# A change to a kernel

A Trainium2 kernel in raw Bass. Each change is traced through the code before it is run; then its result is given, and at the end why.

## The inputs

From the reference program:

~~~python
D_MODEL = 1024
BATCH = 1
SEQ = 256
DEPTH = 2
DEC_BATCH = 8
DEC_SEQ = 1
PAST_LEN = 2048
PAGE_SIZE = 128
MIX_DIM = 2 * D_MODEL
RWKV_DIM = MIX_DIM // 2
RWKV_HEAD = 64
RWKV_HEADS = RWKV_DIM // RWKV_HEAD
DECAY_LORA = 64
AAA_LORA = 64
GATE_LORA = 160
RWKV_PROJ = 3 * RWKV_DIM + DECAY_LORA + AAA_LORA + GATE_LORA
RWKV_GN_EPS = 64e-5
SC_DIM = MIX_DIM // 4
SC_WIDTH = 3
SC_PROJ = 3 * SC_DIM
SSM_DIM = MIX_DIM // 4
SSM_HEADDIM = 64
SSM_HEADS = SSM_DIM // SSM_HEADDIM
SSM_GROUPS = 2
SSM_STATE = 128
SSM_CONV = 4
SSM_CONV_DIM = SSM_DIM + 2 * SSM_GROUPS * SSM_STATE
SSM_PROJ = SSM_DIM + SSM_CONV_DIM + SSM_HEADS
SSD_CHUNK = 128
IN_COLS = RWKV_PROJ + SC_PROJ + SSM_PROJ
D_FF = 2816
NORM_EPS = 1e-6
kernel_name = 'hymba_rwkv7_shortconv_mamba2_macaron_step'
~~~

The reference program's inputs, by name, type and shape:

~~~text
x_prompt: float32 [1, 256, 1024]
x_sample: float32 [8, 1, 1024]
state_rwkv_shift: float32 [2, 8, 3360]
state_rwkv_wkv: float32 [2, 8, 16, 64, 64]
state_sc_buf: float32 [2, 8, 2, 512]
state_ssm_conv: float32 [2, 8, 3, 1024]
state_ssm: float32 [2, 8, 8, 64, 128]
norm_ffn1: float32 [2, 1024]
ffn1_w_in: float32 [2, 1024, 5632]
ffn1_w_out: float32 [2, 2816, 1024]
norm_mix: float32 [2, 1024]
w_in: float32 [2, 1024, 6440]
rwkv_mu: float32 [2, 3360]
rwkv_w0: float32 [2, 1024]
rwkv_w2: float32 [2, 64, 1024]
rwkv_a0: float32 [2, 1024]
rwkv_a2: float32 [2, 64, 1024]
rwkv_g2: float32 [2, 160, 1024]
rwkv_k_k: float32 [2, 1024]
rwkv_k_a: float32 [2, 1024]
rwkv_r_k: float32 [2, 16, 64]
rwkv_ln_w: float32 [2, 1024]
rwkv_ln_b: float32 [2, 1024]
sc_conv_w: float32 [2, 3, 512]
sc_norm: float32 [2, 512]
ssm_conv_w: float32 [2, 4, 1024]
ssm_conv_b: float32 [2, 1024]
ssm_dt_bias: float32 [2, 8]
ssm_A_log: float32 [2, 8]
ssm_D: float32 [2, 8]
ssm_norm: float32 [2, 512]
w_out: float32 [2, 2048, 1024]
norm_ffn2: float32 [2, 1024]
ffn2_w_in: float32 [2, 1024, 5632]
ffn2_w_out: float32 [2, 2816, 1024]
norm_final: float32 [1024]
~~~

## The kernel

This version passes the check below. Parts that the changes do not touch are left out, as marked.

~~~python
from contextlib import ExitStack
import numpy as np
import concourse.bass as bass
from concourse import mybir
F32 = mybir.dt.float32
F32R = mybir.dt.float32r
ALU = mybir.AluOpType
ACT = mybir.ActivationFunctionType
AX = mybir.AxisListType
P = 128
D = 1024
T = 256
NS = 8
N = T + NS
DEPTH = 2
KT = D // P
FF = 2816
FT = FF // P
HS = 64
RT = 8
# ... lines 21 to 28 left out
C = 64
NCH = T // C
# ... lines 31 to 37 left out
ROWS_B = (("sc_conv_w", 12), ("sc_norm", 4), ("ssm_conv_w", 32), ("ssm_conv_b", 8), ("ssm_norm", 4))
COL = {}
# ... lines 40 to 45 left out
def shape_constants():
    i = np.arange(P)
    same = (i[:, None] // C) == (i[None, :] // C)
    parts = {}
    parts["ident"] = np.eye(P)
# ... lines 51 to 61 stand in the diff
                                   np.where(i[None, :] >= i[:, None], 0.0, -1e30)], 1)
    one = np.zeros((P, 8, P))
    pair = np.zeros((P, 4, P))
    for h in range(8):
        one[h, h] = 1.0
        pair[h, h // 2, (h % 2) * HS:(h % 2 + 1) * HS] = 1.0
    parts["row8"] = one.reshape(P, -1)
    parts["pair8"] = pair.reshape(P, -1)
    parts["scan"] = np.tile((np.arange(C + 1) > 0) * 1.0, NCH)[None, :].repeat(P, 0)
    at, where = 0, {}
# ... lines 72 to 75 left out
CONST_WHERE = shape_constants()[1]
class Stage:
    def __init__(self, nc, tag):
        self.nc, self.tag, self.ctx, self.sems, self.named = nc, tag, ExitStack(), [], {}
    def __enter__(self):
        return self
    def sem(self, name):
        s = self.ctx.enter_context(self.nc.semaphore(f"{self.tag}_{name}"))
        self.sems.append(s)
        return s
    def s(self, name):
        if name not in self.named:
            self.named[name] = self.sem(name)
        return self.named[name]
    def sb(self, name, shape, dt=F32):
        return self.ctx.enter_context(self.nc.sbuf_tensor(f"{self.tag}_{name}", shape, dt))
# ... lines 92 to 99 left out
class Stream:
# ... lines 101 to 123 left out
        for (k, c0, w), src in self.pieces[p]:
# ... lines 125 to 143 left out
    def product(self, pe, n, out, x_hi, x_lo, start=True, stop=True):
        _, _, w, k = self.halves[n]
        pe.wait_ge(self.hi_ready, n + 1)
        pe.wait_ge(self.lo_ready[n % 2], n // 2 + 1)
        s = n % self.RING
        for j in range(k):
            pe.matmul(out, self.hi[:, s, j, 0:w], x_hi[:, j], start=start and j == 0, stop=False)
            pe.matmul(out, self.hi[:, s, j, 0:w], x_lo[:, j], start=False, stop=False)
            mm = pe.matmul(out, self.lo[:, s, j, 0:w], x_hi[:, j], start=False, stop=stop and j == k - 1)
        mm.then_inc(self.used, 1)
class Env:
    def const(self, name):
        at, n = CONST_WHERE[name]
        return self.cst[:, at:at + n]
# ... lines 158 to 198 left out
def ffn_stage(nc, env, layer, tag, gain, w_in, w_out):
    with Stage(nc, tag) as st:
        KP = FT // 2
# ... lines 202 to 214 left out
        ws = Stream(st, KP, pieces, halves)
# ... lines 216 to 222 left out
        IN = 2 * FT
        OUT = len(halves)
        with nc.Block() as block:
# ... lines 226 to 258 left out
            def _(dve):
# ... lines 260 to 281 left out
                for mt in range(KT):
                    c, off = mt // 2, mt % 2
# ... lines 284 to 291 left out
            def _(pe):
# ... lines 293 to 301 left out
                for n in range(IN, OUT):
                    c, kh, off = (n - IN) // 4, (n - IN) // 2 % 2, n % 2
                    mt = 2 * c + off
# ... lines 305 to 308 left out
def load_stage(nc, env, d):
    with Stage(nc, "load") as st:
        xp = st.sb("x_rows", [P, 2, D])
        xs = st.sb("x_sample_rows", [NS, D])
# ... lines 313 to 338 left out
def vector_stage(nc, env, layer, d):
    with Stage(nc, "vec") as st:
# ... lines 341 to 344 left out
        zeroed, landed = st.sem("rows_zeroed"), st.sem("rows_landed")
# ... lines 346 to 348 left out
        for which, group in ((0, ROWS_A), (1, ROWS_B)):
            for name, n in group:
                src = d[name][layer]
                at = COL[name] - which * P
                if name in ("rwkv_r_k", "sc_conv_w", "ssm_conv_w"):
                    src = src.rearrange("a b -> (a b)")
# ... lines 355 to 364 left out
        ps = env.ps
        nb = sum(n for _, n in ROWS_B)
# ... lines 367 to 420 left out
        ps = env.ps
# ... lines 422 to 484 left out
        ws = Stream(st, KT, pieces, halves)
# ... lines 486 to 489 left out
        zeroed, prev_in, act_read = st.sem("zeroed"), st.sem("prev_in"), st.sem("act_read")
        last_in, shifted, mu_done = st.sem("last_in"), st.sem("shifted"), st.sem("shift_mu_done")
        H = len(halves)
        ps = env.ps
# ... lines 494 to 576 left out
def short_mixers_stage(nc, env, mix, layer, d):
    with Stage(nc, "ssm") as st:
        s, ps = st.s, env.ps
        ident, ones, mean = env.const("ident"), env.const("ones"), env.const("mean")
# ... lines 581 to 587 left out
        one_row, cum = st.sb("one_row", [8, T]), st.sb("cum", [8, T])
        das = st.sb("dt_sample", [8, 2 * NS])
        tok = st.sb("tok_cum_dt", [P, 4, 8])
# ... lines 591 to 605 left out
        with nc.Block() as block:
# ... lines 607 to 628 left out
            def _(pool):
# ... lines 630 to 633 left out
                for m in range(4):
                    dec = spread[:, m, 0:NS].unsqueeze(2).to_broadcast([P, NS, P])
                    pool.tensor_tensor(hst[:, m], hst[:, m], dec, ALU.mult).then_inc(s("hst_decayed"), 1)
            @block.scalar
            def _(act):
# ... lines 639 to 665 left out
                for g in range(2):
                    act.wait_ge(s("ssm_ms"), g + 1)
                    act.wait_ge(s("sc_inv"), 1)
                    act.activation(root[:, g], ps[:, 4 + g, 0:N], ACT.Sqrt, bias=env.eps[:, 0:1],
                                   scale=D / 256).then_inc(s("ssm_root"), 1)
# ... lines 671 to 694 left out
                dve.tensor_copy(tok[:], ps[:, 4, 0:32].rearrange("p (a h) -> p a h", a=4)).then_inc(s("tok_in"), 1)
# ... lines 696 to 818 left out
            def _(pe):
# ... lines 820 to 898 left out
                for q in range(7):
                    if q >= 4:
                        pe.wait_ge(s("shift_rows_done"), q - 3)
                    for i in range(4 * q, min(4 * q + 4, XT)):
                        mm = pe.transpose(ps[0:9, 4 + q % 4, (i % 4) * P:(i % 4 + 1) * P], mix.last[:, i], ident)
                    mm.then_inc(s("shift_ps"), 1)
# ... lines 905 to 913 stand in the diff
        x_added = st.sem("x_added")
        with nc.Block() as block:
            @block.sync
            def _(sp):
                for p in range(len(pieces)):
                    ws.load(sp, p)
            @block.gpsimd
            def _(pool):
                for n in range(0, len(halves), 2):
                    ws.split_lo(pool, n)
            @block.scalar
# ... lines 925 to 933 stand in the diff
                        ws.split_lo(dve, n + 1)
                        ws.split_lo(dve, n + 3)
                    dve.wait_ge(ws.used, n + 1)
                    dve.tensor_tensor(env.x[:, mt], env.ps[:, mt % 4, 0:N], env.x[:, mt], ALU.add).then_inc(x_added, 1)
# ... lines 938 to 949 stand in the diff
    mix = Mix()
    def make(ctx, name, shape, dt=F32):
        return ctx.enter_context(nc.sbuf_tensor(name, shape, dt))
    with ExitStack() as ctx:
        mix.xs = make(ctx, "xs", [P, XT, N])
        mix.last = make(ctx, "last_rows", [P, XT, 9])
        mix.ys_hi = make(ctx, "y_short_hi", [P, MT - RT, N], F32R)
        mix.ys_lo = make(ctx, "y_short_lo", [P, MT - RT, N], F32R)
        with ExitStack() as short:
            mix.sc = make(short, "sc_proj", [P, 12, N])
            mix.z = make(short, "z", [P, 4, N])
            mix.xbc = make(short, "xbc", [P, 8, 3 + N])
# ... lines 962 to 969 stand in the diff
    with ExitStack() as ctx:
        def make(name, shape, dt=F32):
            return ctx.enter_context(nc.sbuf_tensor(name, shape, dt))
        mix.kkn = make("kk_normed", [P, RT, N])
        mix.nb = make("minus_b", [P, RT, N])
        mix.cum = make("cum_decay", [P, RT, NCH, C + 1])
        mix.sws = make("decay_gate_sample", [P, RT, NS])
        mix.g = make("gate", [P, RT, N])
        mix.bonus = make("bonus", [P, RT, N])
# ... lines 979 to 981 left out
def rwkv_prepare(nc, env, mix, layer, d):
    with Stage(nc, "rprep") as st:
        s, ps = st.s, env.ps
# ... lines 985 to 992 left out
        with nc.Block() as block:
# ... lines 994 to 1000 left out
            def _(pool):
                pool.memset(gates[:, :, :, 0:1], 0.0).then_inc(s("gates_zero"), 1)
                pool.memset(lnb[:], 0.5 * float(np.log(LN_SCALE))).then_inc(s("ln_bias"), 1)
            @block.scalar
            def _(act):
                act.activation(mix.xs[0:64, 24], mix.xs[0:64, 24], ACT.Tanh).then_inc(s("lr_done"), 1)
                act.activation(mix.xs[:, 25], mix.xs[:, 25], ACT.Sigmoid).then_inc(s("lr_done"), 1)
                act.activation(mix.xs[0:32, 26], mix.xs[0:32, 26], ACT.Sigmoid).then_inc(s("lr_done"), 1)
                act.wait_ge(s("gates_zero"), 1)
                for p in range(RT):
                    w_ps, a_ps, g_ps = (ps[:, 2 * i + p % 2, 0:N] for i in range(3))
# ... lines 1012 to 1028 left out
            def _(pe):
                pe.wait_ge(s("lora_in"), 64)
                pe.wait_ge(s("lr_done"), 3)
                for p in range(RT):
                    w_ps, a_ps, g_ps = (ps[:, 2 * i + p % 2, 0:N] for i in range(3))
# ... lines 1034 to 1052 left out
            def _(dve):
# ... lines 1054 to 1059 left out
                for p in range(RT):
                    dve.tensor_tensor_scan(mix.cum[:, p].rearrange("p c t -> p (c t)"), env.const("scan"),
                                           gates[:, p].rearrange("p c t -> p (c t)"), 0.0, ALU.mult,
                                           ALU.add).then_inc(s("cum_done"), 1)
                dve.wait_ge(s("lora_read"), 3 * RT)
                for p in range(RT):
                    if p >= 2:
                        dve.wait_ge(s("k_done"), p - 1)
                    dve.tensor_scalar(fac[:, p % 2], mix.nb[:, p], env.col("rwkv_k_a", p), env.oka[:, p:p + 1],
                                      ALU.mult, ALU.add).then_inc(s("fac_done"), 1)
# ... lines 1070 to 1085 left out
                dve.tensor_tensor(mix.kkn[:], mix.kkn[:], nrm[:], ALU.mult).then_inc(s("kkn_done"), 1)
                dve.wait_ge(s("kkn_done"), 1)
                dve.scalar_tensor_tensor(out=mix.nb[:], in0=mix.kkn[:], scalar=-1.0, in1=mix.nb[:], op0=ALU.mult,
                                         op1=ALU.mult).then_inc(s("nb_done"), 1)
def rwkv_pairs(nc, env, mix, layer, d):
    LV = len(LEVELS)
    with Stage(nc, "pair") as st:
        s, ps = st.s, env.ps
# ... lines 1094 to 1113 stand in the diff
                sp.wait_ge(s("fin_in"), 2 * RT)
                sp.dma_start(d["p_wkv"][layer, 0].rearrange("(m h) i j -> (h i) m j", h=2), fin[:]).then_inc(s("stored"), 16)
                sp.wait_ge(s("stored"), 16)
            @block.gpsimd
            def _(pool):
                def weigh(p):
                    b3 = p % 3
                    pool.wait_ge(s("pq_done"), 2 * p + 2)
                    if p >= 3:
                        pool.wait_ge(s("y_ps"), p - 2)
                    c4 = lambda a: a.rearrange("p (c t) -> p c t", c=NCH)
                    dec, inv = pq[:, b3, 0], pq[:, b3, 1, :, 1:C + 1]
                    for out, x0, x1 in ((ar[:, b3, 0], mix.kkn[:, p, 0:T], dec[:, :, 0:C]),
                                        (bk[:, b3, 0], mix.nb[:, p, 0:T], inv),
# ... lines 1128 to 1151 stand in the diff
                    if p >= 3:
                        act.wait_ge(s("st_in"), 8 * (p - 2))
# ... lines 1154 to 1361 stand in the diff
        state = st.sb("sample_wkv", [P, RT, NS, HS])
        eye = st.sb("eye64", [P, HS])
        diag = st.sb("diag", [P, 2, NS, HS])
        prod, outer = st.sb("prod", [P, NS, HS]), st.sb("outer", [P, NS, HS])
        sav = st.sb("sample_sa", [P, RT, NS])
        wdec = st.sb("sample_decay", [P, RT, NS])
        dev, sq = st.sb("deviation", [P, RT, N]), st.sb("dev_sq", [P, RT, N])
        y, k, v = mix.xs[:, 0:8], mix.xs[:, 8:16], mix.xs[:, 16:24]
        ident, head = env.const("ident"), env.const("head")
# ... lines 1371 to 1373 left out
        with nc.Block() as block:
# ... lines 1375 to 1383 left out
            def _(act):
                act.activation(wdec[:], mix.sws[:], ACT.Exp, scale=-DECAY).then_inc(s("wdec_done"), 1)
                act.wait_ge(s("dev_done"), RT)
                act.activation(sq[:], dev[:], ACT.Square).then_inc(s("dev_sq"), 1)
                for m in range(RT):
                    act.wait_ge(s("var_ps"), m + 1)
# ... lines 1390 to 1398 stand in the diff
                    pe.wait_ge(s("diag_done"), n + 1)
                    if n >= 4:
                        pe.wait_ge(s("row_used"), n - 3)
                    pe.matmul(ps[:, n % 4, :], head, diag[:, n % 2].rearrange("p b j -> p (b j)"), start=True,
# ... lines 1403 to 1415 left out
            def _(dve):
                dve.tensor_tensor(eye[:], ident[:, 0:HS], ident[:, HS:P], ALU.add).then_inc(s("eye"), 1)
                dve.wait_ge(s("eye"), 1)
                dve.wait_ge(s("wdec_done"), 1)
                n = [0]
                def row_diag(vec):
# ... lines 1422 to 1424 left out
                    dve.tensor_tensor(diag[:, i % 2], eye[:].unsqueeze(1).to_broadcast([P, NS, HS]),
                                      vec.unsqueeze(2).to_broadcast([P, NS, HS]), ALU.mult).then_inc(s("diag_done"), 1)
# ... lines 1427 to 1434 left out
                for m in range(RT):
# ... lines 1436 to 1459 left out
                    dve.tensor_tensor(stt, stt, outer[:], ALU.add).then_inc(s("state_new"), 1)
# ... lines 1461 to 1466 left out
                for m in range(RT):
                    dve.wait_ge(s("mean_ps"), m + 1)
                    dve.scalar_tensor_tensor(out=dev[:, m], in0=ps[:, 4 + m % 4, 0:N], scalar=-1.0 / HS, in1=y[:, m],
                                             op0=ALU.mult, op1=ALU.add).then_inc(s("dev_done"), 1)
                dve.wait_ge(s("rstd"), 1)
                dve.tensor_tensor(dev[:], dev[:], sq[:], ALU.mult).then_inc(s("normed"), 1)
                dve.wait_ge(s("normed"), 1)
                for m in range(RT):
                    dve.tensor_scalar(dev[:, m], dev[:, m], env.col("rwkv_ln_w", m), env.col("rwkv_ln_b", m), ALU.mult,
                                      ALU.add).then_inc(s("affine"), 1)
# ... lines 1477 to 1486 stand in the diff
    "p_conv": (DEPTH, 1, 3, D), "p_ssm": (DEPTH, 1, 8, HS, P),
    "s_shift": (DEPTH, NS, RWKV_PROJ), "s_wkv": (DEPTH, NS, 16, HS, HS), "s_sc": (DEPTH, NS, 2, SC),
    "s_conv": (DEPTH, NS, 3, D), "s_ssm": (DEPTH, NS, 8, HS, P),
}
def trunk(nc, d, stages=("ffn1", "mix", "ffn2")):
    with ExitStack() as ctx:
        def sb(name, shape, dt=F32):
            return ctx.enter_context(nc.sbuf_tensor(name, shape, dt))
        env = Env()
        env.cst = sb("cst", [P, sum(n for _, n in CONST_WHERE.values())])
        env.x = sb("x", [P, KT, N])
        env.eps = sb("eps", [P, 3])
        env.cols = sb("cols", [P, NCOLS])
        env.omu = sb("one_minus_mu", [P, XT])
        env.oka = sb("one_minus_ka", [P, RT])
        env.shift = sb("shift_state", [P, XT, NS])
        env.scb = sb("sc_state", [P, ST, 2 * NS])
        env.conv = sb("conv_state", [P, 8, 3 * NS])
        env.heads = sb("ssm_heads", [8, 5])
        env.dcol = sb("ssm_d", [P, 4])
        env.ps = ctx.enter_context(nc.psum_tensor("ps", [P, 8, 512], F32))
# ... lines 1508 to 1534 left out
~~~

## The check

Each version is built for the chip and then run in the instruction-level simulator with its race detector on. The run must end, and the outputs must be finite and agree with the reference within bounds. A version can fail by a data race, a semaphore race, a deadlock, NaN or inf, wrong values, a read of memory that it has not written, or a refusal by the build. The simulator fills memory that was never written with NaN and refuses most reads of bytes that still belong to an earlier tile.

## Change 1, to the kernel above

~~~diff
--- before.py
+++ after.py
@@ -51,11 +51,12 @@
     parts["mean"] = np.full((P, P), 1.0 / D)
     parts["ones"] = np.ones((P, P))
     parts["head"] = same * 1.0
-    parts["cau"] = np.concatenate([same & (i[:, None] < i[None, :]), same & (i[:, None] <= i[None, :])], 1) * 1.0
-    parts["low"] = (same & (i[:, None] > i[None, :])) * 1.0
+    parts["cau2"] = np.concatenate([same & (i[:, None] < i[None, :]), same & (i[:, None] <= i[None, :])], 1) * 1.0
+    parts["eye64"] = np.concatenate([np.eye(C), np.eye(C)], 0)
     def level(b):
         return ((i[:, None] // (2 * b)) == (i[None, :] // (2 * b))) & (i[:, None] % (2 * b) >= b) & (i[None, :] % (2 * b) < b)
     parts["first"] = np.concatenate([level(1), level(1).T], 1) * 1.0
+    parts["first_compact"] = np.concatenate([level(1)[0:C, 0:C]] * 2, 0) * 1.0
     parts["levels"] = np.concatenate([level(b).T for b in LEVELS], 1) * 1.0
     t = np.arange(T)
     parts["neg"] = np.concatenate([np.where(t[None, :] >= i[:, None], 0.0, -1e30),
@@ -905,9 +906,12 @@
 def output_stage(nc, env, mix, layer, d):
     with Stage(nc, "out") as st:
         w = d["w_out"][layer].rearrange("(k p) c -> p k c", p=P)
+        yr_hi = st.sb("y_rwkv_hi", [P, RT, N], F32R)
+        yr_lo = st.sb("y_rwkv_lo", [P, RT, N], F32R)
+        y_hi_done, y_lo_done = st.sem("y_hi_done"), st.sem("y_lo_done")
         pieces, halves = [], []
         for c in range(KT // 2):
-            for kh in range(2):
+            for kh in (1, 0):
                 halves += [(len(pieces), off * P, P, KT) for off in range(2)]
                 pieces.append([((KT, 0, 2 * P), w[:, kh * KT:(kh + 1) * KT, c * 2 * P:(c + 1) * 2 * P])])
         ws = Stream(st, KT, pieces, halves)
@@ -925,9 +929,15 @@
             def _(act):
                 for n in range(len(halves)):
                     ws.split_hi(act, n)
+                    if n < 4:
+                        act.activation(yr_hi[:, 2 * n:2 * n + 2], mix.xs[:, 2 * n:2 * n + 2], ACT.Copy).then_inc(y_hi_done, 1)
             @block.vector
             def _(dve):
                 ws.split_lo(dve, 1)
+                for n in range(4):
+                    dve.wait_ge(y_hi_done, n + 1)
+                    dve.tensor_tensor(yr_lo[:, 2 * n:2 * n + 2], mix.xs[:, 2 * n:2 * n + 2],
+                                      yr_hi[:, 2 * n:2 * n + 2].bitcast(F32), ALU.subtract).then_inc(y_lo_done, 1)
                 for mt in range(KT):
                     n = 4 * (mt // 2) + 2 + mt % 2
                     if mt % 2 == 0:
@@ -938,12 +948,15 @@
             @block.tensor
             def _(pe):
                 for n in range(len(halves)):
-                    c, kh, off = n // 4, n // 2 % 2, n % 2
+                    c, second, off = n // 4, n // 2 % 2, n % 2
                     mt = 2 * c + off
-                    if mt >= 4 and kh == 0:
+                    if mt >= 4 and not second:
                         pe.wait_ge(x_added, mt - 3)
-                    ws.product(pe, n, env.ps[:, mt % 4, 0:N], (mix.yr_hi, mix.ys_hi)[kh], (mix.yr_lo, mix.ys_lo)[kh],
-                               start=kh == 0, stop=kh == 1)
+                    if n == 2:
+                        pe.wait_ge(y_hi_done, 4)
+                        pe.wait_ge(y_lo_done, 4)
+                    ws.product(pe, n, env.ps[:, mt % 4, 0:N], (mix.ys_hi, yr_hi)[second], (mix.ys_lo, yr_lo)[second],
+                               start=not second, stop=second == 1)
 class Mix:
     pass
 def mix_stages(nc, env, layer, d):
@@ -962,8 +975,6 @@
             mix.dt = make(short, "dt", [8, N])
             projection_stage(nc, env, mix, layer, d)
             short_mixers_stage(nc, env, mix, layer, d)
-        mix.yr_hi = make(ctx, "y_rwkv_hi", [P, RT, N], F32R)
-        mix.yr_lo = make(ctx, "y_rwkv_lo", [P, RT, N], F32R)
         rwkv_stage(nc, env, mix, layer, d)
         output_stage(nc, env, mix, layer, d)
 def rwkv_stage(nc, env, mix, layer, d):
@@ -1094,20 +1105,22 @@
         pq = st.sb("decays", [P, 3, 2, NCH, C + 1])
         ar = st.sb("a_r", [P, 3, 2, T])
         bk = st.sb("b_k", [P, 3, 2, T])
-        tok = st.sb("tok", [P, 2, 3, 2, P])
-        nbr = st.sb("n_br", [P, 2, 2, 2, 2, P])
-        akr = st.sb("ak_kr", [P, 2, 2, 2, 2, P])
-        low = st.sb("n_low", [P, 4, P])
-        lev = st.sb("n_levels", [P, 4, LV, P])
-        x = st.sb("inverse", [P, 2, 2, 4, P])
-        t1 = st.sb("n_x", [P, 4, P])
+        tok = st.sb("tok", [P, 3, 3, 2, P])
+        gm = st.sb("products", [P, 3, 4, 4, P])
+        lev = st.sb("n_levels", [P, LV, 4, P])
+        xc = st.sb("inverse", [P, 2, 2, 4, C])
+        xtb = st.sb("inverse_t", [P, 2, 4, P])
+        t1c, t1b = st.sb("n_x", [P, 4, C]), st.sb("n_x_block", [P, 4, P])
         rhs = st.sb("rhs", [P, P])
         sa = st.sb("sa", [P, 2, 2, P])
         s0 = st.sb("state", [P, P])
         fin = st.sb("final_state", [P, RT, C])
         r, k, v = mix.xs[:, 0:8], mix.xs[:, 8:16], mix.xs[:, 16:24]
-        ident, cau, lowm = env.const("ident"), env.const("cau"), env.const("low")
-        first, levels = env.const("first"), env.const("levels")
+        ident, cau = env.const("ident"), env.const("cau2")
+        first, levels, eye = env.const("first"), env.const("levels"), env.const("eye64")
+        firstc = env.const("first_compact")
+        half = (slice(0, C), slice(C, P))
+        T1B, UB, GB, CB, YB, TB, SB = 0, 1, 2, 4, 5, 6, 7
         with nc.Block() as block:
             @block.sync
             def _(sp):
@@ -1128,24 +1141,24 @@
                                         (ar[:, b3, 1], r[:, p, 0:T], dec[:, :, 1:C + 1]),
                                         (bk[:, b3, 1], k[:, p, 0:T], inv)):
                         pool.tensor_tensor(c4(out), c4(x0), x1, ALU.mult).then_inc(s("weighed"), 1)
-                pool.memset(s0[:], 0.0).then_inc(s("s0_zero"), 1)
+                pool.memset(s0[:], 0.0).then_inc(s("zeroed"), 1)
+                pool.memset(t1b[:], 0.0).then_inc(s("zeroed"), 1)
                 weigh(0)
                 for p in range(RT):
-                    pool.wait_ge(s("masked"), 6 * p + 6)
-                    nt = nbr[:, p % 2, :, :, 0].rearrange("p q c t -> p (q c) t")
-                    if p >= 2:
-                        pool.wait_ge(s("sa_ps"), 4 * (p - 1))
-                    pool.tensor_tensor(x[:, p % 2, 0], low[:], first[:, 0:P].unsqueeze(1).to_broadcast([P, 4, P]),
-                                       ALU.mult).then_inc(s("first_done"), 1)
-                    pool.tensor_tensor(x[:, p % 2, 1], nt, first[:, P:2 * P].unsqueeze(1).to_broadcast([P, 4, P]),
-                                       ALU.mult).then_inc(s("first_done"), 1)
-                    if p:
-                        pool.wait_ge(s("t1_ps"), LV * p)
-                    for i in range(LV):
-                        pool.tensor_tensor(lev[:, :, i], nt, levels[:, i * P:(i + 1) * P].unsqueeze(1).to_broadcast([P, 4, P]),
-                                           ALU.mult).then_inc(s("lev_done"), 1)
                     if p + 1 < RT:
                         weigh(p + 1)
+                    pool.wait_ge(s("masked"), 4 * p + 4)
+                    nt = gm[:, p % 3, :, 0]
+                    def level(i):
+                        if p:
+                            pool.wait_ge(s("t1_ps"), LV * (p - 1) + i + 1)
+                        pool.tensor_tensor(lev[:, i], nt, levels[:, i * P:(i + 1) * P].unsqueeze(1).to_broadcast([P, 4, P]),
+                                           ALU.mult).then_inc(s("lev_done"), 1)
+                    level(0)
+                    pool.tensor_tensor(xtb[:, p % 2], nt, first[:, P:2 * P].unsqueeze(1).to_broadcast([P, 4, P]),
+                                       ALU.mult).then_inc(s("first_done"), 1)
+                    for i in range(1, LV):
+                        level(i)
             @block.scalar
             def _(act):
                 def decays(p):
@@ -1154,208 +1167,241 @@
                         act.wait_ge(s("weighed"), 4 * (p - 2))
                     for i, sign in enumerate((-DECAY, DECAY)):
                         act.activation(pq[:, p % 3, i], mix.cum[:, p], ACT.Exp, scale=sign).then_inc(s("pq_done"), 1)
-                def tokens(p):
-                    act.wait_ge(s("tok_ps"), 2 * p + 1)
-                    if p >= 2:
-                        act.wait_ge(s("y_ps"), p - 1)
-                    act.activation(tok[:, p % 2, 0:2].rearrange("p a c f -> p (a c f)"), ps[:, 6, :],
-                                   ACT.Copy).then_inc(s("tok_in"), 1)
-                    act.wait_ge(s("tok_ps"), 2 * p + 2)
-                    act.activation(tok[:, p % 2, 2].rearrange("p c f -> p (c f)"), ps[:, 6, 0:T],
-                                   ACT.Copy).then_inc(s("tok_in"), 1)
+                def tokens(p, part):
+                    act.wait_ge(s("tok_ps"), 2 * p + part + 1)
+                    dst, w = (tok[:, p % 3, 0:2], 512) if part == 0 else (tok[:, p % 3, 2:3], T)
+                    act.activation(dst.rearrange("p a c f -> p (a c f)"), ps[:, TB, 0:w], ACT.Copy).then_inc(s("tok_in"), 1)
                 def t1_copy(p, i):
                     n = LV * p + i
                     act.wait_ge(s("t1_ps"), n + 1)
                     if n:
                         act.wait_ge(s("u_ps"), n)
-                    act.activation(t1[:].rearrange("p q t -> p (q t)"), ps[:, 0, :], ACT.Copy).then_inc(s("t1_in"), 1)
+                    act.activation(t1c[:].rearrange("p q t -> p (q t)"), ps[:, T1B, 0:4 * C], ACT.Copy).then_inc(s("t1c_in"), 1)
                 def rhs_copy(p, c):
-                    w, n = slice(C * (c % 2), C * (c % 2) + C), 4 * p + c
+                    w, n = half[c % 2], 4 * p + c
                     act.wait_ge(s("rhs_ps"), n + 1)
-                    act.activation(rhs[w], ps[w, 3, 0:P], ACT.Copy).then_inc(s("rhs_in"), 1)
+                    act.activation(rhs[w], ps[w, SB, 0:P], ACT.Copy).then_inc(s("rhs_in"), 1)
                 def sa_copy(p, c):
-                    w, n = slice(C * (c % 2), C * (c % 2) + C), 4 * p + c
+                    w, n = half[c % 2], 4 * p + c
                     act.wait_ge(s("sa_ps"), n + 1)
-                    act.activation(sa[w, p % 2, c // 2], ps[w, 4, 0:P], ACT.Copy).then_inc(s("sa_in"), 1)
+                    act.activation(sa[w, p % 2, c // 2], ps[w, TB, 0:P], ACT.Copy).then_inc(s("sa_in"), 1)
                 def state_copy(p, c):
                     n = 4 * p + c
                     act.wait_ge(s("st_ps"), n + 1)
-                    act.wait_ge(s("s0_zero"), 1)
+                    act.wait_ge(s("zeroed"), 2)
                     if p and c == 0:
                         act.wait_ge(s("fin_ps"), p)
                     for h in range(2):
-                        q = slice(C * h, C * h + C)
-                        act.activation(s0[q, q], ps[q, 7, q], ACT.Copy,
+                        q = half[h]
+                        act.activation(s0[q, q], ps[q, SB, q], ACT.Copy,
                                        scale=pq[q, p % 3, 0, c, C:C + 1]).then_inc(s("st_in"), 1)
                 def final_copy(p):
                     act.wait_ge(s("fin_ps"), p + 1)
                     for h in range(2):
-                        q = slice(C * h, C * h + C)
-                        act.activation(fin[q, p], ps[q, 7, q], ACT.Copy).then_inc(s("fin_in"), 1)
+                        q = half[h]
+                        act.activation(fin[q, p], ps[q, SB, q], ACT.Copy).then_inc(s("fin_in"), 1)
                 decays(0)
-                for p in range(RT + 1):
-                    if p < RT:
-                        tokens(p)
-                    if p + 1 < RT:
-                        decays(p + 1)
+                for g in range(RT + 2):
+                    l, c = g - 1, g - 2
                     for i in range(LV):
-                        if p < RT:
-                            t1_copy(p, i)
-                        if p and i:
-                            state_copy(p - 1, i - 1)
-                        if p and i < NCH:
-                            rhs_copy(p - 1, i)
-                            sa_copy(p - 1, i)
-                    if p:
-                        final_copy(p - 1)
+                        if 0 <= l < RT:
+                            t1_copy(l, i)
+                        if c >= 0 and i:
+                            state_copy(c, i - 1)
+                        if c >= 0 and i < NCH:
+                            rhs_copy(c, i)
+                        if g < RT and i < 2:
+                            tokens(g, i)
+                        if c >= 0 and i < NCH:
+                            sa_copy(c, i)
+                        if i == 1 and g + 1 < RT:
+                            decays(g + 1)
+                    if c >= 0:
+                        final_copy(c)
             @block.vector
             def _(dve):
-                for p in range(RT + 1):
-                    if p < RT:
-                        if p >= 2:
-                            dve.wait_ge(s("y_ps"), p - 1)
-                        if p:
-                            dve.wait_ge(s("first_done"), 2 * p)
-                        for q in range(2):
-                            dve.wait_ge(s("g_ps"), 2 * p + q + 1)
-                            two = lambda a: a.unsqueeze(1).to_broadcast([P, 2, 2 * P])
-                            for b, dst in ((0, nbr), (1, akr)):
-                                dve.tensor_tensor(dst[:, p % 2, q].rearrange("p c k t -> p c (k t)"),
-                                                  ps[:, b, :].rearrange("p (c t) -> p c t", c=2), two(cau),
-                                                  ALU.mult).then_inc(s("masked"), 1)
-                            dve.tensor_tensor(low[:, 2 * q:2 * q + 2], ps[:, 2, 0:2 * P].rearrange("p (c t) -> p c t", c=2),
-                                              lowm.unsqueeze(1).to_broadcast([P, 2, P]), ALU.mult).then_inc(s("masked"), 1)
-                        dve.wait_ge(s("first_done"), 2 * p + 2)
-                        xt = x[:, p % 2].rearrange("p a q t -> p (a q) t")
-                        dve.tensor_tensor(xt, xt, ident.unsqueeze(1).to_broadcast([P, 8, P]), ALU.add).then_inc(s("x_up"), 1)
-                        for i in range(LV):
-                            dve.wait_ge(s("x_up"), (LV + 1) * p + i + 1)
-                            dve.wait_ge(s("u_ps"), LV * p + i + 1)
-                            if i < LV - 1:
-                                dve.tensor_tensor(xt, xt, ps[:, 1:3, :].rearrange("p a (q t) -> p (a q) t", q=4),
-                                                  ALU.add).then_inc(s("x_up"), 1)
-                            else:
-                                dve.tensor_tensor(x[:, p % 2, 1], x[:, p % 2, 1],
-                                                  ps[:, 2, :].rearrange("p (q t) -> p q t", q=4), ALU.add).then_inc(s("x_up"), 1)
-                    if p:
-                        dve.wait_ge(s("y_ps"), p)
-                        dve.tensor_copy(r[:, p - 1, 0:T], ps[:, 5, 0:T]).then_inc(s("y_in"), 1)
+                def mask(p, j):
+                    dve.wait_ge(s("g_ps"), 4 * p + j + 1)
+                    if p >= 3 and j == 0:
+                        dve.wait_ge(s("y_ps"), p - 2)
+                    dve.tensor_tensor(gm[:, p % 3, j].rearrange("p (a k) t -> p a (k t)", a=2),
+                                      ps[:, GB + j % 2, :].rearrange("p (a t) -> p a t", a=2),
+                                      cau[:].unsqueeze(1).to_broadcast([P, 2, 2 * P]), ALU.mult).then_inc(s("masked"), 1)
+                def t1_block(p, i):
+                    n = LV * p + i
+                    dve.wait_ge(s("t1c_in"), n + 1)
+                    for w in half:
+                        dve.tensor_copy(t1b[w, :, w], t1c[w]).then_inc(s("t1b_in"), 1)
+                def update(p, i):
+                    n = LV * p + i
+                    dve.wait_ge(s("u_ps"), n + 1)
+                    dve.wait_ge(s("x_up"), n + p + 1)
+                    a = 0 if i < LV - 1 else 1
+                    dst = xc[:, p % 2, a:2].rearrange("p a q t -> p (a q t)")
+                    dve.tensor_tensor(dst, dst, ps[:, UB, a * T:2 * T], ALU.add).then_inc(s("x_up"), 1)
+                    if i < LV - 1:
+                        dve.wait_ge(s("x_up"), n + p + 2)
+                        for w in half:
+                            dve.tensor_copy(xtb[w, p % 2, :, w], xc[w, p % 2, 1]).then_inc(s("xtb_up"), 1)
+                def start(p):
+                    four = lambda a: a.unsqueeze(1).to_broadcast([P, 4, C])
+                    if p >= 2:
+                        dve.wait_ge(s("sa_ps"), 4 * (p - 1))
+                    dve.wait_ge(s("c_ps"), 2 * p + 2)
+                    dve.tensor_tensor(xc[:, p % 2, 0], ps[:, CB, 0:4 * C].rearrange("p (q t) -> p q t", q=4), four(firstc),
+                                      ALU.mult).then_inc(s("start"), 1)
+                    dve.wait_ge(s("first_done"), p + 1)
+                    dve.tensor_tensor(xtb[:, p % 2], xtb[:, p % 2], ident.unsqueeze(1).to_broadcast([P, 4, P]),
+                                      ALU.add).then_inc(s("start"), 1)
+                    dve.wait_ge(s("start"), 4 * p + 1)
+                    dve.tensor_tensor(xc[:, p % 2, 0], xc[:, p % 2, 0], four(eye), ALU.add).then_inc(s("x_up"), 1)
+                    dve.wait_ge(s("start"), 4 * p + 2)
+                    for w in half:
+                        dve.tensor_copy(xc[w, p % 2, 1], xtb[w, p % 2, :, w]).then_inc(s("start"), 1)
+                dve.wait_ge(s("zeroed"), 2)
+                for g in range(RT + 2):
+                    l, c = g - 1, g - 2
+                    for i in range(LV):
+                        if 0 <= l < RT:
+                            t1_block(l, i)
+                        if g < RT and i < 4:
+                            mask(g, i)
+                        if 0 <= l < RT:
+                            update(l, i)
+                    if g < RT:
+                        start(g)
+                    if c >= 0:
+                        dve.wait_ge(s("y_ps"), c + 1)
+                        dve.tensor_copy(r[:, c, 0:T], ps[:, YB, 0:T]).then_inc(s("y_in"), 1)
             @block.tensor
             def _(pe):
-                def turn(p):
-                    pe.wait_ge(s("weighed"), 4 * p + 4)
-                    if p:
-                        pe.wait_ge(s("tok_in"), 2 * p)
-                    for i in range(2):
+                def turn(p, part):
+                    if part == 0:
+                        pe.wait_ge(s("weighed"), 4 * p + 4)
+                    if p or part:
+                        pe.wait_ge(s("tok_in"), 2 * p + part)
+                    src = [bk[:, p % 3, 0], bk[:, p % 3, 1]] if part == 0 else [v[:, p]]
+                    for i, x0 in enumerate(src):
                         for cp in range(2):
-                            mm = pe.transpose(ps[:, 6, (2 * i + cp) * P:(2 * i + cp + 1) * P],
-                                              bk[:, p % 3, i, cp * P:(cp + 1) * P], ident)
+                            at = (2 * i + cp) * P
+                            mm = pe.transpose(ps[:, TB, at:at + P], x0[:, cp * P:(cp + 1) * P], ident)
                     mm.then_inc(s("tok_ps"), 1)
-                    pe.wait_ge(s("tok_in"), 2 * p + 1)
-                    for cp in range(2):
-                        mm = pe.transpose(ps[:, 6, cp * P:(cp + 1) * P], v[:, p, cp * P:(cp + 1) * P], ident)
-                    mm.then_inc(s("tok_ps"), 1)
-                def gram(p, q):
-                    h = slice(C * q, C * q + C)
-                    if q:
-                        pe.wait_ge(s("masked"), 6 * p + 3)
-                    elif p:
-                        pe.wait_ge(s("x_up"), (LV + 1) * p)
-                    for cp in range(2):
-                        c = slice(cp * P, cp * P + P)
-                        pe.matmul(ps[:, 0, cp * T:cp * T + T], bk[h, p % 3, 0, c], ar[h, p % 3, :, c], start=True, stop=True)
-                        pe.matmul(ps[:, 1, cp * T:cp * T + T], bk[h, p % 3, 1, c], ar[h, p % 3, :, c], start=True, stop=True)
-                        mm = pe.matmul(ps[:, 2, c], ar[h, p % 3, 0, c], bk[h, p % 3, 0, c], start=True, stop=True)
-                    mm.then_inc(s("g_ps"), 1)
+                def gram(p, j):
+                    h, cp, bank = half[j // 2], j % 2, GB + j % 2
+                    c, n = slice(cp * P, cp * P + P), 4 * p + j
+                    if n >= 2:
+                        pe.wait_ge(s("masked"), n - 1)
+                    if j == 0:
+                        pe.wait_ge(s("weighed"), 4 * p + 4)
+                        if p:
+                            pe.wait_ge(s("start"), 4 * p)
+                    pe.matmul(ps[:, bank, 0:T], bk[h, p % 3, 0, c], ar[h, p % 3, :, c], start=True, stop=True)
+                    pe.matmul(ps[:, bank, T:2 * T], bk[h, p % 3, 1, c], ar[h, p % 3, :, c], start=True,
+                              stop=True).then_inc(s("g_ps"), 1)
+                    if j == 2:
+                        pe.wait_ge(s("c_ps"), 2 * p + 1)
+                    for w in range(2):
+                        t = slice(cp * P + w * C, cp * P + w * C + C)
+                        mm = pe.matmul(ps[half[w], CB, j * C:j * C + C], ar[h, p % 3, 0, t], bk[h, p % 3, 0, t], start=True,
+                                       stop=True)
+                    if j % 2:
+                        mm.then_inc(s("c_ps"), 1)
                 def level_t1(p, i):
-                    pe.wait_ge(s("x_up"), (LV + 1) * p + i + 1)
-                    pe.wait_ge(s("lev_done"), LV * p + i + 1)
-                    if i == 0:
-                        pe.wait_ge(s("masked"), 6 * p + 6)
-                    else:
-                        pe.wait_ge(s("t1_in"), LV * p + i)
+                    n = LV * p + i
+                    pe.wait_ge(s("x_up"), n + p + 1)
+                    pe.wait_ge(s("lev_done"), n + 1)
+                    if n:
+                        pe.wait_ge(s("t1c_in"), n)
                     for q in range(4):
-                        mm = pe.matmul(ps[:, 0, q * P:(q + 1) * P], lev[:, q, i], x[:, p % 2, 0, q], start=True, stop=True)
+                        mm = pe.matmul(ps[:, T1B, q * C:(q + 1) * C], lev[:, i, q], xc[:, p % 2, 0, q], start=True, stop=True)
                     mm.then_inc(s("t1_ps"), 1)
                 def level_u(p, i):
-                    pe.wait_ge(s("t1_in"), LV * p + i + 1)
+                    n = LV * p + i
+                    pe.wait_ge(s("t1c_in"), n + 1)
+                    pe.wait_ge(s("x_up"), n + p + 1)
+                    if i == 0:
+                        pe.wait_ge(s("start"), 4 * p + 4)
+                    else:
+                        pe.wait_ge(s("xtb_up"), 2 * ((LV - 1) * p + i))
+                    if i < LV - 1:
+                        for q in range(4):
+                            pe.matmul(ps[:, UB, q * C:(q + 1) * C], xtb[:, p % 2, q], t1c[:, q], start=True, stop=True)
+                    pe.wait_ge(s("t1b_in"), 2 * n + 2)
                     for q in range(4):
-                        c = slice(q * P, (q + 1) * P)
-                        if i < LV - 1:
-                            pe.matmul(ps[:, 1, c], x[:, p % 2, 1, q], t1[:, q], start=True, stop=True)
-                        mm = pe.matmul(ps[:, 2, c], t1[:, q], x[:, p % 2, 1, q], start=True, stop=True)
+                        mm = pe.matmul(ps[:, UB, T + q * C:T + (q + 1) * C], t1b[:, q], xc[:, p % 2, 1, q], start=True, stop=True)
                     mm.then_inc(s("u_ps"), 1)
                 def chunk_rhs(p, c):
-                    cp, w, n = c // 2, slice(C * (c % 2), C * (c % 2) + C), 4 * p + c
+                    cp, w, n = c // 2, half[c % 2], 4 * p + c
                     if c == 0:
                         pe.wait_ge(s("x_up"), (LV + 1) * (p + 1))
                         pe.wait_ge(s("tok_in"), 2 * p + 2)
-                    if n:
-                        pe.wait_ge(s("rhs_in"), n)
+                        if p:
+                            pe.wait_ge(s("fin_in"), 2 * p)
+                    else:
+                        pe.wait_ge(s("st_in"), 2 * n)
                     for h in range(2):
-                        f = slice(C * h, C * h + C)
-                        mm = pe.matmul(ps[w, 3, f], akr[:, p % 2, h, cp, 0, w], tok[:, p % 2, 2, cp, f], start=h == 0,
+                        f = half[h]
+                        mm = pe.matmul(ps[w, SB, f], gm[:, p % 3, 2 * h + cp, 2, w], tok[:, p % 3, 2, cp, f], start=h == 0,
                                        stop=c == 0, skip_group_check=True)
                     if c:
-                        pe.wait_ge(s("st_in"), 2 * n)
-                        mm = pe.matmul(ps[w, 3, 0:P], ar[:, p % 3, 0, c * C:c * C + C], s0[:], start=False, stop=True,
+                        mm = pe.matmul(ps[w, SB, 0:P], ar[:, p % 3, 0, c * C:c * C + C], s0[:], start=False, stop=True,
                                        skip_group_check=True)
                     mm.then_inc(s("rhs_ps"), 1)
                     if c % 2 == 0:
                         if p and c == 0:
                             pe.wait_ge(s("y_in"), p)
                         for h in range(2):
-                            f = slice(C * h, C * h + C)
-                            pe.matmul(ps[f, 5, cp * P:cp * P + P], tok[:, p % 2, 2, cp, f], akr[:, p % 2, h, cp, 1],
+                            f = half[h]
+                            pe.matmul(ps[f, YB, cp * P:cp * P + P], tok[:, p % 3, 2, cp, f], gm[:, p % 3, 2 * h + cp, 3],
                                       start=c == 0, stop=False, skip_group_check=True)
                     if c:
-                        pe.matmul(ps[:, 5, c * C:c * C + C], s0[:], ar[:, p % 3, 1, c * C:c * C + C], start=False, stop=False,
+                        pe.matmul(ps[:, YB, c * C:c * C + C], s0[:], ar[:, p % 3, 1, c * C:c * C + C], start=False, stop=False,
                                   skip_group_check=True)
                 def chunk_sa(p, c):
-                    cp, w, n = c // 2, slice(C * (c % 2), C * (c % 2) + C), 4 * p + c
+                    cp, w, n = c // 2, half[c % 2], 4 * p + c
                     pe.wait_ge(s("rhs_in"), n + 1)
-                    if n:
-                        pe.wait_ge(s("sa_in"), n)
+                    pe.wait_ge(s("tok_in"), 2 * min(p + 3, RT) if c else min(2 * (p + 2) + 1, 2 * RT))
                     for h in range(2):
-                        f = slice(C * h, C * h + C)
-                        mm = pe.matmul(ps[w, 4, f], x[w, p % 2, 1, 2 * h + cp, w], rhs[w, f], start=True, stop=True)
+                        f = half[h]
+                        mm = pe.matmul(ps[w, TB, f], xc[w, p % 2, 1, 2 * h + cp], rhs[w, f], start=True, stop=True)
                     mm.then_inc(s("sa_ps"), 1)
                 def chunk_state(p, c):
-                    cp, w, n = c // 2, slice(C * (c % 2), C * (c % 2) + C), 4 * p + c
-                    if c == 0 and p:
-                        pe.wait_ge(s("fin_in"), 2 * p)
+                    cp, w, n = c // 2, half[c % 2], 4 * p + c
                     if c:
-                        pe.matmul(ps[:, 7, 0:P], ident, s0[:], start=True, stop=False)
-                    pe.matmul(ps[:, 7, 0:P], tok[w, p % 2, 1, cp], tok[w, p % 2, 2, cp], start=c == 0, stop=False)
+                        pe.matmul(ps[:, SB, 0:P], ident, s0[:], start=True, stop=False)
+                    pe.matmul(ps[:, SB, 0:P], tok[w, p % 3, 1, cp], tok[w, p % 3, 2, cp], start=c == 0, stop=False)
                     pe.wait_ge(s("sa_in"), n + 1)
-                    pe.matmul(ps[:, 7, 0:P], tok[w, p % 2, 0, cp], sa[w, p % 2, cp], start=False,
+                    pe.matmul(ps[:, SB, 0:P], tok[w, p % 3, 0, cp], sa[w, p % 2, cp], start=False,
                               stop=True).then_inc(s("st_ps"), 1)
                     if c % 2:
                         for h in range(2):
-                            f = slice(C * h, C * h + C)
-                            mm = pe.matmul(ps[f, 5, cp * P:cp * P + P], sa[:, p % 2, cp, f], nbr[:, p % 2, h, cp, 1],
+                            f = half[h]
+                            mm = pe.matmul(ps[f, YB, cp * P:cp * P + P], sa[:, p % 2, cp, f], gm[:, p % 3, 2 * h + cp, 1],
                                            start=False, stop=c == 3, skip_group_check=True)
                         if c == 3:
                             mm.then_inc(s("y_ps"), 1)
-                for p in range(RT + 1):
-                    if p < RT:
-                        turn(p)
-                        gram(p, 0)
-                        gram(p, 1)
+                for g in range(RT + 2):
+                    l, c = g - 1, g - 2
                     for i in range(LV):
-                        if p < RT:
-                            level_t1(p, i)
-                        if p and i:
-                            chunk_state(p - 1, i - 1)
-                        if p and i < NCH:
-                            chunk_rhs(p - 1, i)
-                        if p < RT:
-                            level_u(p, i)
-                        if p and i < NCH:
-                            chunk_sa(p - 1, i)
-                    if p:
-                        pe.wait_ge(s("st_in"), 8 * p)
-                        pe.transpose(ps[:, 7, 0:P], s0[:], ident).then_inc(s("fin_ps"), 1)
+                        if 0 <= l < RT:
+                            level_t1(l, i)
+                        if c >= 0 and i:
+                            chunk_state(c, i - 1)
+                        if c >= 0 and i < NCH:
+                            chunk_rhs(c, i)
+                        if g < RT and i < 2:
+                            turn(g, i)
+                        if g < RT and i == 0:
+                            gram(g, 0)
+                        if 0 <= l < RT:
+                            level_u(l, i)
+                        if c >= 0 and i < NCH:
+                            chunk_sa(c, i)
+                        if g < RT and i < 3:
+                            gram(g, i + 1)
+                    if c >= 0:
+                        pe.wait_ge(s("st_in"), 8 * (c + 1))
+                        pe.transpose(ps[:, SB, 0:P], s0[:], ident).then_inc(s("fin_ps"), 1)
 def rwkv_finish(nc, env, mix, layer, d):
     with Stage(nc, "rfin") as st:
         s, ps = st.s, env.ps
@@ -1390,9 +1436,6 @@
                     act.activation(sq[:, m], ps[:, m % 4, 0:N], ACT.Ln, bias=env.eps[:, 1:2], scale=1.0 / HS).then_inc(s("var_ln"), 1)
                 act.wait_ge(s("var_ln"), RT)
                 act.activation(sq[:], sq[:], ACT.Exp, scale=-0.5).then_inc(s("rstd"), 1)
-                for m in range(RT):
-                    act.wait_ge(s("y_out"), m + 1)
-                    act.activation(mix.yr_hi[:, m], dev[:, m], ACT.Copy).then_inc(s("y_hi"), 1)
             @block.tensor
             def _(pe):
                 for n in range(RT * V):
@@ -1477,10 +1520,7 @@
                 dve.wait_ge(s("affine"), RT)
                 step(dve.tensor_tensor(dev[:], dev[:], mix.bonus[:], ALU.add))
                 for m in range(RT):
-                    dve.tensor_tensor(dev[:, m], dev[:, m], mix.g[:, m], ALU.mult).then_inc(s("y_out"), 1)
-                for m in range(RT):
-                    dve.wait_ge(s("y_hi"), m + 1)
-                    dve.tensor_tensor(mix.yr_lo[:, m], dev[:, m], mix.yr_hi[:, m].bitcast(F32), ALU.subtract).then_inc(s("y_lo"), 1)
+                    dve.tensor_tensor(y[:, m], dev[:, m], mix.g[:, m], ALU.mult).then_inc(s("y_out"), 1)
 OUTS = {
     "y_prompt": (1, T, D), "y_sample": (NS, 1, D),
     "p_shift": (DEPTH, 1, RWKV_PROJ), "p_wkv": (DEPTH, 1, 16, HS, HS), "p_sc": (DEPTH, 1, 2, SC),
~~~

### Trace

1. Hunks in order.
   - Constants: `cau`→`cau2`, `low` dropped, `eye64` and `first_compact` added.
   - Output stage: `yr_hi`/`yr_lo` become local and are split from `mix.xs[:, 0:8]`; piece order is (1, 0); new sems `y_hi_done`, `y_lo_done`.
   - `mix_stages`: `mix.yr_hi`/`mix.yr_lo` dropped.
   - Pairs stage: new tiles `gm`, `xc`, `xtb`, `t1c`, `t1b`, and `lev` with its dims reordered; a three-group pipeline; banks T1B 0, UB 1, GB 2-3, CB 4, YB 5, TB 6, SB 7.
   - Finish stage: the y split is dropped and the result goes to `y` = `mix.xs[:, 0:8]`.

2. Constants. `eye64` is [128,64] and `first_compact` is [128,64]; `cau2` is 256 wide. Level(1) is periodic over 64, so its 64x64 corner repeated serves both partition halves. Does anyone else use `cau` or `low`? Only the pairs stage shows such a use. `rwkv_finish` has its own tile `eye64` under the stage tag "rfin", so the names stay apart.

3. Output stage. Halves n=0,1 now carry kh=1 (`ys`), and n=2,3 carry kh=0 (`yr`). `second = n//2%2` picks `(ys, yr)[second]`, with start on the first; this matches. ACT interleaves `split_hi(n)` with yr copies for n<4, giving `y_hi_done` 4. DVE does `split_lo(1)` and then four subtractions; PE at n==2 waits for both counts. `split_lo(dve, 3)` sits in the mt loop. Can ACT stall? `split_hi(0..3)` may need a ring slot freed by `used`; the ring depth is left out. If RING were 2, `split_hi(2)` would need used≥1, and product(0) needs only hi and lo of 0, so it proceeds. With `split_hi(3)` behind used≥2, product(1) needs `split_lo(1)`, which DVE issues first. All four ACT copies then finish before product(2).

4. Finish stage. `y[:, m]` is written from `dev` and `mix.g`. `y` was read by the `dev` subtraction, with `dev_done` counted by later waits, and by the PE mean product, which `mean_ps` covers. Is there a wait between the bonus add and the gate multiply? The definition of `step` is left out, but the call `step(...)` stands there unchanged. `y_out` is no longer waited on; the block end comes before the output stage.

5. Pool in pairs. `zeroed` reaches 2 on s0 and t1b. `weigh(0)`; then for p: `weigh(p+1)`, wait masked 4p+4, level(0), xtb, levels 1..4. LV is left out; `i < NCH` with `state_copy(i-1)` for i up to LV-1 must cover chunks 0..3, so LV=5 (levels 2..32). Level i of p waits t1_ps ≥ 5(p-1)+i+1, the last reader of `lev[:, i]`. xtb slot p%2 was last read by p-2's level_u; is that ordered? level(0) for p waits t1_ps ≥ 5(p-1)+1, and PE issues level_t1(p-1,0) after level_u(p-2,4), in order; TensorE matmuls complete in order. DVE's reads of that xtb: start(p-2) copies count through `start` 4(p-1), awaited by PE level_u(p-2,0). DVE writes xtb_up were awaited by level_u. Closed.

6. Pool `weigh(p+1)` now runs before masked(p). It writes slot (p+1)%3, with wait y_ps ≥ p-1 when p+1≥3. Last readers in pair p-2 are chunk work, finished before y_ps p-1, except `state_copy` reading pq (a different buffer, guarded by `st_in` in decays) and c=3's final matmul, which precedes y. `ar` reads in chunk_rhs precede. Does ACT `pq` for p+1 come? decays(g+1) in group g at i=1, with `weighed` 4(p-2).. and st_in 8(p-2). decays(g+1) for g=2 is p=3: st_in ≥ 8. In group 2, c=0: ACT's own state_copy(0,3) happens at i=4 of the same group, whereas decays(3) stands at i=1 of group 2.

7. Numbers for that suspicion. The printed act code is `if p >= 3: act.wait_ge(s("st_in"), 8 * (p - 2))`. With p=3 this is st_in ≥ 8. st_in is incremented twice by each `state_copy(c, i-1)`, at i=1..4 in ACT group g=2 for pair 0. In ACT's program order in group 2: i=0: t1_copy(1,0), rhs_copy(0,0), tokens(2,0), sa_copy(0,0). i=1: t1_copy(1,1), state_copy(0,0) (st_in 2), rhs_copy, tokens, sa_copy, then decays(g+1=3). At that moment st_in is 2 and the remaining six increments stand behind this wait on the same queue.

8. Does a line between alter this? The diff context at the decays function shows hunk `@@ -1154,208 +1167,241 @@` preceded by the lines `if p >= 3:` and `act.wait_ge(s("st_in"), 8 * (p - 2))` and, inside the hunk, `act.wait_ge(s("weighed"), 4 * (p - 2))`. The two lines lie between the hunks (old 1152-1153) and are unchanged: `def decays(p):` / `if p >= 3:` / `act.wait_ge(s("st_in"), 8 * (p - 2))`. The hunk offset is +13 on both sides of them, so nothing was added or removed there. Only `state_copy` increments `st_in`.

9. How the earlier schedule met it: `decays(p + 1)` ran in iteration p and `state_copy(p - 1, ...)` in the same iteration, so pair 0 was finished in iteration 1 and decays(3) in iteration 2 found st_in = 8. The new pipeline delays the chunk work by one more group (`c = g - 2`), so pair 0's chunks run in group 2, while `decays(g + 1)` still reaches pair 3 in group 2. The count needed is 8; the count reachable is 2, from state_copy(0,0) at i=1.

10. Is group 2 reached? Groups 0 and 1: decays(1) and decays(2) have p<3 and no wait. In group 0, PE does turn(0,0), gram(0,0), gram(0,1), turn(0,1), gram(0,2), gram(0,3); the mask waits follow masked n-1. ACT tokens(0,0), tokens(0,1) follow `tok_ps`. DVE start(0) waits c_ps 2 and first_done 1; Pool gives it after masked 4. Pool's weigh(1) needs pq_done 4, from decays(1) in ACT group 0. Pool's weigh(2) needs pq_done 6, from decays(2) in ACT group 1, i=1. ACT group 1 needs t1_ps 1 and 2, whose chain (x_up 1, lev_done, t1b, u_ps, xtb_up) has no link to pair 2. At i=0 of group 1, PE's turn(1,0) needs weighed 8, which weigh(1) supplies. No earlier block appears in these queues; were there one, it would be a hang as well.

11. The DVE masks, briefly: gm slot p%3 waits y_ps p-2 at p≥3, and mask(3,·) sits in group 3, after pair 0. PE's bank TB is shared by turn and chunk_sa; tok_in counts 2(p+2)+1 and 2(p+3) order them. chunk_sa(0,0) waits tok_in ≥ 5, met by tokens(2,0) before sa_copy(0,0) in ACT order. These do not alter the finding.

12. Weighing. ACT in group 2 waits for st_in ≥ 8 at decays(3), with the instructions that would raise st_in from 2 to 8 queued behind it. The Trainium skill's PSUM page states that the ScalarE queue is strict FIFO, so nothing passes the wait. PE then stops at chunk_rhs(0,2) or before, and DVE and Pool follow. This happens on every schedule, with no earlier fault found. The forecast is a deadlock.

Verdict before the run: it deadlocks (chance of passing: 3 in 100).

### Result

The version deadlocked.

~~~text
DeadlockException: Deadlock detected!
simulate(): machine quiescent with 32 timeline(s) still parked — deadlock:
  Core 0: ACT waits for an instruction of its own.
  The program has branches, so an instruction said to be still to come may never run.
  Core 0: ACT is stuck at I-6571 (EventSemaphore, just before kernel.py:1169): pair_st_in (Sem254) is 2 and must be >= 8. ACT I-6562 (Activation, kernel.py:1196) adds 1 o
~~~

## Trying a fix

Steps 6 to 9 found it. ACT stands at kernel.py:1169, the `st_in` wait of `decays(3)`: `pair_st_in` is 2, must be 8. The activation named at kernel.py:1196 is a later `state_copy` on ACT; the message is cut there. The repair must put `decays(g + 1)` behind `state_copy(c, 3)`.

~~~diff
--- before.py
+++ after.py
@@ -1215,5 +1215,5 @@
                         if c >= 0 and i < NCH:
                             sa_copy(c, i)
-                        if i == 1 and g + 1 < RT:
+                        if i == LV - 1 and g + 1 < RT:
                             decays(g + 1)
                     if c >= 0:
~~~

At `i == LV - 1` the four state copies of pair `g - 2` precede `decays(g + 1)`, so `st_in` is `8 * (g - 1)`, exactly the count needed, and the three `pq` slots stay safe. Pool gets `pq_done` later, but `weigh(g + 1)` feeds only group `g + 1`, and ACT's group `g` uses levels from Pool's previous iteration, so no cycle arises. The remaining risk is a race or wrong value in code the deadlock kept from running, including the output stage. Chance of passing: 83 in 100.

The patched version passed the check.

The pass confirms that the wait is met once `decays(g + 1)` follows the state copies; no chip ran it. It cures the fault, giving up the earlier place of the exponentials, also in groups 0 and 1, where no slot is reused. After the `i` loop, before `final_copy(c)`, would serve too. "kernel.py:1169": the message says just before it; by the hunk's numbering 1169 is the exponential in `decays`, and the `st_in` wait is line 1166. "must put": a fourth `pq` slot, with the wait lowered to `8 * (p - 3)`, would also remove the self-wait; its SBUF room is not shown. "a later `state_copy`": `I-6562` lies before `I-6571`, so likely an already issued copy. "feeds only group `g + 1`": `chunk_rhs(g + 1, c)` reads `ar` in group `g + 3`.

## Why change 1 failed

The deciding rule is program order: a wait cannot be met by increments that stand behind it on its own queue. The PSUM page calls ScalarE's queue strict FIFO, so a chip would hang too (not run).

In the passing kernel `state_copy(p - 1, i - 1)` ran one iteration after its pair, so pair 0 was finished before `decays(3)`.

The trace in hindsight. The forecast of a deadlock was right, and for the real cause. Step 7 decided it, step 8 established that the wait line was unchanged, and step 9 named what protected it before; all three hold. PE stops at `chunk_rhs(0, 2)`, which waits for st_in >= 4.

Step 5's LV of 5 is inferred from the loop bounds, since `LEVELS` is left out. The patched version leans on it as well: `state_copy(c, 3)` comes no later than `i == LV - 1` only if LV is at least 5.

Step 3 left the ring depth open, and step 4 rested partly on unprinted waits. The patched version keeps the output and finish stages of the change as they were and passes, so neither doubt hid a fault that the check finds.

To carry over. When a software pipeline gains a stage, recheck every wait that guards reuse of a rotating buffer. Count which increments can arrive without passing that wait, on its own queue or on one that depends on it, and check whether the slot count still covers the longer distance between producer and last reader.
